# A change to a kernel

A Trainium2 kernel in raw Bass. Each change is traced through the code before it is run; then its result is given, and at the end why.

## The inputs

From the reference program:

~~~python
D_MODEL = 1024
BATCH = 1
SEQ = 128
DEPTH = 2
DEC_BATCH = 1
DEC_SEQ = 512
PAST_LEN = 128
F32 = jnp.float32
GRID_W = 64
POS_BASE = 10000.0
N_DIR = 2
N_EVEN = (DEPTH + 1) // 2
N_ODD = DEPTH // 2
N_MOD = 6
CHUNK = 64
SHORT_CONV = 3
NORM_EPS = 1e-6
A_HEAD_DIM = 128
A_WIDTH = D_MODEL // 2
A_HEADS = A_WIDTH // A_HEAD_DIM
A_FGATE_LO = 3.0
A_FGATE_HI = 6.0
A_COLS = (A_WIDTH, A_WIDTH, A_WIDTH, A_WIDTH, 2 * N_DIR * A_HEADS)
A_IN = sum(A_COLS)
B_HEAD_DIM = 64
B_WIDTH = D_MODEL // 2
B_HEADS = B_WIDTH // B_HEAD_DIM
B_DECAY_RANK = 64
B_AAA_RANK = 64
B_GATE_RANK = 128
B_DECAY_SCALE = 0.606531
B_W0_LO = -6.5
B_W0_HI = -1.5
B_LN_EPS = 64e-5
B_COLS = (B_WIDTH, B_WIDTH, B_WIDTH, N_DIR * B_DECAY_RANK, B_AAA_RANK, B_GATE_RANK)
B_IN = sum(B_COLS)
EVEN_IN = A_IN + B_IN
C_INNER = 2 * D_MODEL
C_HEAD_DIM = 64
C_HEADS = C_INNER // C_HEAD_DIM
C_GROUPS = 8
C_STATE = 128
C_BC = C_GROUPS * C_STATE
C_XBC = C_INNER + 2 * C_BC
ODD_IN = sum(ODD_COLS)
~~~

The reference program's inputs, by name, type and shape:

~~~text
x_prompt: float32 [1, 128, 1024]
x_sample: float32 [1, 512, 1024]
state_mlstm_c: float32 [1, 1, 2, 4, 128, 128]
state_mlstm_n: float32 [1, 1, 2, 4, 128]
state_mlstm_m: float32 [1, 1, 2, 4]
state_rwkv: float32 [1, 1, 2, 8, 64, 64]
state_ssd: float32 [1, 1, 2, 32, 64, 128]
c: float32 [1, 1024]
c_ctx: float32 [1024]
mod_w: float32 [2, 1024, 6144]
mod_b: float32 [2, 6144]
norm_w: float32 [2, 2, 1024]
ffn_w_in: float32 [2, 1024, 5632]
ffn_w_out: float32 [2, 2816, 1024]
ev_w_in: float32 [1, 1024, 3920]
ev_a_conv_w: float32 [1, 3, 1024]
ev_a_conv_b: float32 [1, 1024]
ev_a_gate_b: float32 [1, 2, 2, 4]
ev_a_norm_w: float32 [1, 512]
ev_b_mu: float32 [1, 1856]
ev_b_w0: float32 [1, 2, 512]
ev_b_w_up: float32 [1, 2, 64, 512]
ev_b_a0: float32 [1, 512]
ev_b_a_up: float32 [1, 64, 512]
ev_b_g_up: float32 [1, 128, 512]
ev_b_k_k: float32 [1, 512]
ev_b_k_a: float32 [1, 512]
ev_b_u: float32 [1, 2, 512]
ev_b_ln_w: float32 [1, 512]
ev_b_ln_b: float32 [1, 512]
ev_w_out: float32 [1, 1024, 1024]
od_w_in: float32 [1, 1024, 6208]
od_conv_w: float32 [1, 3, 4096]
od_conv_b: float32 [1, 4096]
od_dt_bias: float32 [1, 2, 32]
od_a_log: float32 [1, 2, 32]
od_d: float32 [1, 32]
od_norm_w: float32 [1, 2048]
od_w_out: float32 [1, 2048, 1024]
final_norm_w: float32 [1024]
~~~

## The kernel

This version passes the check below. Parts that the changes do not touch are left out, as marked.

~~~python
from contextlib import ExitStack, contextmanager
import concourse.bass as bass
from concourse import mybir
ALU = mybir.AluOpType
ACT = mybir.ActivationFunctionType
AX_X = mybir.AxisListType.X
F32 = mybir.dt.float32
P = 128
DM = 1024
KD = DM // P
LATN, CTXN = 512, 128
T = LATN + CTXN
LAT, CTX = slice(0, LATN), slice(LATN, T)
PAD = 644
PLAT, PCTX = slice(1, 1 + LATN), slice(LATN + 2, LATN + 2 + CTXN)
NCH = T // P
CT = NCH - 1
# ... lines 18 to 26 left out
R64 = 64
def chunk(c):
    return slice(c * P, (c + 1) * P)
def pchunk(c):
    a = 1 + c * P if c < CT else PCTX.start
    return slice(a, a + P)
def p64(c):
    a = 1 + c * R64 if c < 8 else PCTX.start + (c - 8) * R64
# ... lines 35 to 41 stand in the diff
C_POSC = C_POSR + 4 * 8
NCONST = C_POSC + 4 * 64
V_MODB, V_NORM = 0, 96
V_CW, V_CB, V_AN, V_MU, V_W0, V_A0, V_KK, V_KA, V_U, V_LW, V_LB, V_FIN = (
    128, 152, 160, 164, 179, 187, 191, 195, 199, 207, 211, 215)
V_OCW, V_OCB = 256, 352
V_ONW, V_C, V_N = 384, 400, 416
NVT = 4
class Count:
# ... lines 51 to 55 left out
    def done(self, ins):
        ins.then_inc(self.sem, 1)
        self.next()
@contextmanager
def turns(eng, n, counts):
    start = [c.n for c, _ in counts]
# ... lines 62 to 71 left out
def _build(ctx, nc, a, outs):
    V, A, E = nc.vector, nc.scalar, nc.tensor
    def sb(name, shape):
        return ctx.enter_context(nc.sbuf_tensor(name, shape, F32))
    def sem(name):
        return ctx.enter_context(nc.semaphore(name))
    const = sb("const", [P, NCONST])
# ... lines 79 to 85 stand in the diff
    posr = const[:, C_POSR:C_POSC].rearrange("p (f r) -> p f r", f=4)
    posc = const[:, C_POSC:NCONST].rearrange("p (f r) -> p f r", f=4)
    vec = sb("vec", [P, NVT * P])
    mod = sb("mod", [P, 96, 2])
    x = sb("x", [P, KD, T])
    ring = sb("ring", [P, 4, KD, P])
    amp = sb("amp", [P, KD, 2])
    rstd = sb("rstd", [P, T])
# ... lines 94 to 100 stand in the diff
        n = 1
        for s in shape:
            n *= s
        v = arena[:, top[0]:top[0] + n]
        top[0] += n
        assert top[0] <= NAR, top[0]
        if len(shape) == 2:
            v = v.rearrange("p (a b) -> p a b", a=shape[0])
        elif len(shape) == 3:
            v = v.rearrange("p (a b c) -> p a b c", a=shape[0], b=shape[1])
        elif len(shape) == 4:
            v = v.rearrange("p (a b c d) -> p a b c d", a=shape[0], b=shape[1], c=shape[2])
        return v
    bank = ctx.enter_context(nc.psum_tensor("bank", [P, 8, 512], F32))
# ... lines 115 to 120 left out
    at_end = {e: sem(f"{e}_stage_end") for e in ("pe", "act", "dve")}
# ... lines 122 to 124 left out
    la, lv = Count(None, act_chain), Count(None, dve_chain)
    def fence(me):
        eng = eng_of[me]
        eng.drain().then_inc(at_end[me], 1)
        stage_no[me] += 1
        for e in at_end:
            eng.wait_ge(at_end[e], stage_no[me])
    nloads = [0]
    def load(dst, src):
        eng_of["act"].dma_start(dst, src).then_inc(loaded, 16)
        nloads[0] += 1
    nstores = [0]
    def store(dst, src):
        eng_of["act"].dma_start(dst, src).then_inc(stored, 16)
        nstores[0] += 1
    stages = []
    unit0, out0 = [0], [0]
    def fetch(sp, s, q, src, kt, cols):
        sp.wait_ge(unit_done, q * 4 + s + 1)
        sp.dma_start(ring[:, s, 0:kt, 0:cols], src).then_inc(w_ready[s], 16)
    def unit(s, q, pr, v, rhs, kt, m=P, first=True, last=True):
# ... lines 146 to 149 left out
        for k in range(kt):
            st, en = first and k == 0, last and k == kt - 1
            E.matmul(pair[pr][0:m, 0:LATN], ring[:, s, k, 0:m], rhs[:, k, LAT], start=st, stop=en)
            mm = E.matmul(pair[pr][0:m, LATN:T], ring[:, s, k, 0:m], rhs[:, k, CTX], start=st, stop=en)
# ... lines 154 to 156 left out
    def stage_load():
# ... lines 158 to 162 left out
        def act(act):
            load(const[:, :], a["consts"])
            act.wait_ge(c_s, 1)
            def put(row, src, n):
                t, r = row // P, row % P
                load(rows[r:r + n, t, :], src)
# ... lines 169 to 196 left out
            for e in range(2):
                A.activation(dsk[64 * e:64 * e + 64, :], d_all[64 * e:64 * e + 64, e::2], ACT.Copy)
# ... lines 199 to 201 left out
        def dve(dve):
# ... lines 203 to 205 left out
            lv.done(V.memset(rstd[:, :], 0.0))
            for f in range(KD):
                pr = pairs[f % 2]
                dve.wait_ge(x_s, f + 1)
                if f < 4:
                    pos = posr[:, f, :].unsqueeze(2).to_broadcast([P, 8, 64])
# ... lines 212 to 229 left out
    def stage_mod():
# ... lines 231 to 250 left out
        def act(act):
            with turns(act, 12, []) as i:
                for o in range(2):
                    act.wait_ge(unit_done, i * 8 + (u0 + 4 * o + 4 + 4))
                    A.activation(mod[:, bass.ds(i * 8 + 4 * o, 4), :], pair[o][:, 0:8].rearrange("p (n s) -> p n s", s=2),
                                 ACT.Copy).then_inc(psum_free[o], 1)
# ... lines 257 to 264 left out
    def stage_norm(src, dst, kt, scale_at, weight, shift_at, name):
        sq_s, ss_s, m_s, rt_s, h_s = (sem(f"{name}_{n}") for n in ("squares", "sum", "mean", "root", "scaled"))
        sq = dst if kt == KD else take(2, T)
        ring2 = 0 if kt == KD else 2
        def act(act):
            for k in range(kt):
                if ring2 and k >= 2:
                    act.wait_ge(ss_s, k - 1)
                A.activation(sq[:, k % 2 if ring2 else k, :], src[:, k, :], ACT.Square).then_inc(sq_s, 1)
# ... lines 274 to 282 left out
        def pe(pe):
            for k in range(kt):
                pe.wait_ge(sq_s, k + 1)
# ... lines 286 to 288 left out
        def dve(dve):
# ... lines 290 to 297 left out
            for k in range(kt):
                if scale_at is not None:
                    for s, c in ((1, LAT), (0, CTX)):
                        ins = V.scalar_tensor_tensor(dst[:, k, c], src[:, k, c], amp[:, k, s:s + 1], rstd[:, c],
                                                     ALU.mult, ALU.mult)
                else:
                    ins = V.scalar_tensor_tensor(dst[:, k, :], src[:, k, :], weight[:, k:k + 1], rstd[:, :],
                                                 ALU.mult, ALU.mult)
                ins.then_inc(h_s, 1)
        return pe, act, dve
    def stage_even_in(h, qk, vo, pb, gates):
# ... lines 309 to 333 left out
        def act(act):
            q = u0 // 4
            def evac(i, q, s, tile, dst, padded):
                unit_wait(act, i + q, s)
                if padded:
                    A.activation(dst[:, tile, PLAT], pair[s % 2][:, LAT], ACT.Copy)
                    A.activation(dst[:, tile, PCTX], pair[s % 2][:, CTX], ACT.Copy).then_inc(psum_free[s % 2], 1)
                else:
                    A.activation(dst[:, tile, :], pair[s % 2][:, 0:T], ACT.Copy).then_inc(psum_free[s % 2], 1)
# ... lines 343 to 356 left out
            A.activation(pb[0:64, 14, PCTX], pair[0][0:64, CTX], ACT.Copy).then_inc(psum_free[0], 1)
            unit_wait(act, q, 3)
            A.activation(gates[0:16, :], pair[1][0:16, 0:T], ACT.Copy).then_inc(psum_free[1], 1)
# ... lines 360 to 397 left out
    def stage_mlstm(qk, vo, gates, ha, out_c, out_n, out_m):
        gl_s, ga_s, tp_s, tc_s = sem("g_abs"), sem("g_ln"), sem("gate_products"), sem("gate_copies")
        both = take(4, 4, P)
# ... lines 401 to 406 left out
        ml, ms, me, dec, sc, wcol, tt = (take(2, NCH, 4) for _ in range(7))
# ... lines 408 to 426 left out
        def act(act):
# ... lines 428 to 435 left out
            for n, (c, d, k) in enumerate(order):
# ... lines 437 to 442 left out
                A.activation(fl(em), bank[:, 1, :], ACT.Exp, scale=-1.0).then_inc(q_s, 1)
                A.activation(fl(ee), fl(tmp), ACT.Exp, scale=-1.0).then_inc(e_s, 1)
# ... lines 445 to 520 left out
        def dve(dve):
# ... lines 522 to 561 left out
            lv.done(V.tensor_tensor(f2(dec), f2(tt), f2(me), ALU.subtract))
            lv.done(V.tensor_tensor(f2(sc), f2(ml), f2(me), ALU.subtract))
            lv.done(V.tensor_tensor(f2(wcol), f2(ecol), f2(ml), ALU.subtract))
# ... lines 565 to 573 left out
            for c in range(NCH):
                for n, buf in enumerate((ktok, vtok)):
# ... lines 576 to 582 left out
            for n, (c, d, k) in enumerate(order):
                lv.done(V.tensor_tensor(kw[:, :, :], ktok[:, c, :, :], wcol[:, d, c, :].unsqueeze(2).to_broadcast([P, 4, P]),
# ... lines 585 to 589 left out
                for h in range(4):
                    ins = V.tensor_scalar(tmp[:, h, :], bank[:, 0, h * P:(h + 1) * P], acol[:, d, c, h:h + 1], 0.0,
                                          ALU.subtract, ALU.max)
                ins.then_inc(rd_s, 1)
# ... lines 594 to 596 left out
                lv.done(V.tensor_tensor(ee[:, :, :], ee[:, :, :], mask[d].unsqueeze(1).to_broadcast([P, 4, P]), ALU.mult))
# ... lines 598 to 613 left out
                b4 = lambda v: v[:, d, c, :].unsqueeze(2).to_broadcast([P, 4, P + 1])
                for hh in range(2):
                    lv.done(V.tensor_tensor(ctmp[:, 2 * hh:2 * hh + 2, :],
                                            bank[:, 5 + hh, 0:2 * (P + 1)].rearrange("p (h t) -> p h t", h=2),
                                            sc[:, d, c, 2 * hh:2 * hh + 2].unsqueeze(2).to_broadcast([P, 2, P + 1]), ALU.mult))
# ... lines 619 to 632 left out
    def seen_first(order):
        out, seen = set(), set()
        for c, d, _ in order:
# ... lines 636 to 639 left out
    def stage_head_norm(y, onesm, n, eps, weight, bias, name, finish):
        s_s, x_s, v_s, r_s = (sem(f"{name}_{k}") for k in ("sum", "centred", "var", "root"))
        sq, rs = take(T), take(T)
# ... lines 643 to 657 left out
        def dve(dve):
            for j in range(4):
                t = y[:, j, :]
                dve.wait_ge(s_s, j + 1)
                lv.done(V.scalar_tensor_tensor(t, pairs[0][:, 0:T], -1.0 / n, t, ALU.mult, ALU.add))
# ... lines 663 to 665 left out
                lv.done(V.tensor_scalar(rs, pairs[1][:, 0:T], 1.0 / n, eps, ALU.mult, ALU.add))
                dve.sem_inc(x_s, 1)
                dve.wait_ge(r_s, j + 1)
                lv.done(V.reciprocal(rs, rs))
                lv.done(V.scalar_tensor_tensor(t, t, weight[:, j:j + 1], rs, ALU.mult, ALU.mult))
                if bias is not None:
                    lv.done(V.tensor_scalar(t, t, bias[:, j:j + 1], None, ALU.add))
                finish(dve, j)
# ... lines 674 to 680 stand in the diff
        pad2 = ((LAT, PLAT), (CTX, PCTX))
        def act(act):
            act.dma_start(wup, a["ev_b_w_up"][0].rearrange("d r n -> (d r) n")).then_inc(l_s, 16)
            act.dma_start(aup[0:64, :], a["ev_b_a_up"][0]).then_inc(l_s, 16)
            A.activation(pb[:, 12, 1:643], pb[:, 12, 1:643], ACT.Tanh)
            A.activation(pb[:, 13, 1:643], pb[:, 13, 1:643], ACT.Sigmoid).then_inc(t_s, 1)
            n = 0
            for j in range(4):
                for kind in range(3):
                    act.wait_ge(p_s, n + 1)
                    src = pair[n % 2][:, 0:T]
                    if kind == 0:
                        ins = A.activation(av[:, j, :], src, ACT.Sigmoid, bias=col(V_A0 + j))
                    else:
                        ins = A.activation(ld[:, kind - 1, j, :], src, ACT.Sigmoid, bias=col(V_W0 + 4 * (kind - 1) + j))
                    ins.then_inc(c_s, 1)
# ... lines 697 to 700 left out
        def pe(pe):
# ... lines 702 to 704 left out
            for j in range(4):
                for kind in range(3):
# ... lines 707 to 709 left out
                    r = (pb[0:64, 14], pb[0:64, 12], pb[64:128, 12])[kind]
# ... lines 711 to 719 left out
        def dve(dve):
            for j in range(4):
                for c, pc in pad2:
                    lv.done(V.tensor_scalar(kk[:, j, c], pb[:, 4 + j, pc], col(V_KK + j), None, ALU.mult))
                lv.done(V.tensor_tensor(tmp[:, 0, :], kk[:, j, :], kk[:, j, :], ALU.mult))
                dve.sem_inc(n_s, 1)
                dve.wait_ge(p_s, 12 + j + 1)
                lv.done(V.tensor_copy(tmp[:, 1, :], pairs[2][:, 0:T]))
# ... lines 728 to 731 left out
                lv.done(V.tensor_tensor(kk[:, j, :], kk[:, j, :], tmp[:, 1, :], ALU.mult))
            dve.wait_ge(c_s, 12)
            for j in range(4):
                lv.done(V.tensor_scalar(tmp[:, 0, :], av[:, j, :], -1.0, col(V_KA + j), ALU.add, ALU.mult))
                for c, pc in pad2:
                    lv.done(V.scalar_tensor_tensor(pb[:, 4 + j, pc], tmp[:, 0, c], 1.0, pb[:, 4 + j, pc],
                                                   ALU.add, ALU.mult))
                lv.done(V.tensor_tensor(av[:, j, :], av[:, j, :], kk[:, j, :], ALU.mult))
                for d in range(2):
                    lv.done(V.tensor_scalar(ld[:, d, j, :], ld[:, d, j, :], -DECAY, None, ALU.mult))
                    lv.done(V.tensor_tensor_scan(cum[:, d, j, :], rst, ld[:, d, j, :], 0.0, ALU.mult, ALU.add))
                c64 = lambda v: v[:, 1, j, :].rearrange("p (c t) -> p c t", t=R64)
                end = c64(cum)[:, :, R64 - 1:R64]
# ... lines 745 to 763 stand in the diff
        two = lambda name: [sem(f"rw_{name}_{d}") for d in "fb"]
# ... lines 765 to 771 stand in the diff
        flat = lambda v: v.rearrange("p j t -> p (j t)")
        steps = [(8, 9)] + [(9, 8)] + [(k, 7 - k) for k in range(8)]
        def gcol(d, j):
            return bank[:, 4 * d + j // 2, (j % 2) * 192:(j % 2) * 192 + 192]
        def vcol(d, j):
# ... lines 777 to 782 stand in the diff
                    mm = E.matmul(out[h, j, :], lhs[h, j, :], rhs[h, j, :], start=True, stop=True)
            return mm
        def act(act):
            for dd in range(2):
                for e in range(2):
                    act.dma_start(sin[e * 64:e * 64 + 64, dd], a["state_rwkv"][0, 0, dd].rearrange(
# ... lines 789 to 795 stand in the diff
                exps(0, d)
            for n in range(len(steps)):
                for l in range(1, 6):
                    for d in range(2):
                        if l == 1 and n + 1 < len(steps):
                            act.wait_ge(x_s[d], n + 1)
# ... lines 802 to 807 stand in the diff
                        for e in range(2):
                            store(out_s[0, 0, dd].rearrange("(j e) v k -> e v j k", e=2)[e],
                                  U[e * 64:e * 64 + 64, dd])
                    act.wait_ge(stored, 16 * nstores[0])
                    act.sem_inc(ld_s, 1)
        def pe(pe):
            pe.wait_ge(ld_s, 64)
            for d in range(2):
                for h in hp:
                    for j in js:
                        mm = E.matmul(wb[d][h, j, :], sin[h, d, j, :], i64[h, :], start=True, stop=True)
            mm.then_inc(io_s, 1)
            for n, cc in enumerate(steps):
                more = 1 if n > 1 else 0
                for d in range(2):
                    if n == 0:
                        pe.wait_ge(sc_s[d], 1)
                    pe.wait_ge(x_s[d], n + 1)
                    for h in hp:
                        for j in js:
                            E.matmul(vcol(d, j)[h], pb[h, 8 + j, p64(cc[d])], i64[h, :], start=True, stop=True)
# ... lines 829 to 852 stand in the diff
                            E.matmul(wb[d][h, j, :], pri[h, d, j, 0:64], S[h, d, j, :], start=True, stop=False)
                            mm = E.matmul(wb[d][h, j, :], gk[h, d, j, 0:64], vt[h, d, j, :], start=False, stop=True)
# ... lines 855 to 861 stand in the diff
                        for j in js:
                            o = xb[d][h, 0, j, :]
                            E.matmul(o, gk[h, d, j, 128:192], vt[h, d, j, :], start=True, stop=False)
                            E.matmul(o, gb[h, d, j, 128:192], U[h, d, j, :], start=False, stop=True)
                            o = xb[d][h, 1, j, :]
                            E.matmul(o, S[h, d, j, :], pri[h, d, j, 64:128], start=True, stop=False)
                            E.matmul(o, vt[h, d, j, :], gk[h, d, j, 64:128], start=False, stop=False)
                            mm = E.matmul(o, U[h, d, j, :], gb[h, d, j, 64:128], start=False, stop=True)
                    mm.then_inc(sq_s[d], 1)
                if n == 1:
                    for d in range(2):
                        pe.wait_ge(sc_s[d], 4 * n + 5)
                        for h in hp:
                            for j in js:
                                mm = E.matmul(wb[d][h, j, :], S[h, d, j, :], i64[h, :], start=True, stop=True)
                    mm.then_inc(io_s, 1)
        def dve(dve):
            dve.wait_ge(io_s, 1)
            sav = rwkv_saved
            for d in range(2):
# ... lines 882 to 887 stand in the diff
            def factors(n, d):
                c = steps[n][d]
# ... lines 890 to 896 stand in the diff
                V.tensor_copy(dend[:, d, :].unsqueeze(2), e2[:, d, :, e:e + 1]).then_inc(x_s[d], 1)
            def grams(dst, d, v):
                for half in range(2):
                    src = bank[:, d * 4 + half, 0:384].rearrange("p (j m t) -> p j m t", j=2, m=3)
                    V.tensor_tensor(dst[:, d, 2 * half:2 * half + 2, 0:128].rearrange("p j (m t) -> p j m t", m=2),
                                    src[:, :, 0:2, :], mk[:, d, :, :].unsqueeze(1).to_broadcast([P, 2, 2, R64]), ALU.mult)
                    if v:
                        V.tensor_copy(vt[:, d, 2 * half:2 * half + 2, :],
# ... lines 905 to 913 stand in the diff
                for d in range(2):
# ... lines 915 to 941 stand in the diff
                for d in range(2):
                    dve.wait_ge(sq_s[d], 3 * n + 2)
                    V.tensor_scalar(U[:, d], wb[d], -1.0, None, ALU.mult).then_inc(sc_s[d], 1)
                for d in range(2):
                    dve.wait_ge(sq_s[d], 3 * n + 3)
                    if n == 1:
                        dve.wait_ge(sc_s[d], 4 * n + 3)
                    lv.done(V.tensor_tensor(S[:, d], S[:, d], xb[d][:, 0], ALU.add))
                    V.tensor_tensor(S[:, d], S[:, d], dend[:, d, :].unsqueeze(2).to_broadcast([P, 4, R64]),
                                    ALU.mult).then_inc(sc_s[d], 1)
                    t = slice(cc[d] * R64, cc[d] * R64 + R64)
                    if cc[d] in seen:
                        V.tensor_tensor(y[:, :, t], y[:, :, t], xb[d][:, 1], ALU.add).then_inc(sc_s[d], 1)
                    else:
                        V.tensor_copy(y[:, :, t], xb[d][:, 1]).then_inc(sc_s[d], 1)
                        seen.add(cc[d])
                    if n + 1 < len(steps):
                        dve.wait_ge(sc_s[d], 4 * n + 5 + (1 if n > 1 else 0))
                        factors(n + 1, d)
                if n == 1:
                    dve.wait_ge(io_s, 2)
                    for d in range(2):
                        lv.done(V.tensor_copy(U[:, d], wb[d]))
# ... lines 965 to 971 stand in the diff
        l_s, t_s, p_s, d_s = (sem(f"ro_{k}") for k in ("weights", "products_in", "products", "read"))
        def act(act):
            act.dma_start(gup, a["ev_b_g_up"][0]).then_inc(l_s, 16)
        def pe(pe):
            pe.wait_ge(l_s, 16)
            for j in range(4):
# ... lines 978 to 980 left out
                for c, pc in ((LAT, PLAT), (CTX, PCTX)):
                    E.matmul(pairs[0][:, c], blk, tmp[:, j % 2, pc], start=True, stop=True)
                    mm = E.matmul(pairs[1][:, c], gup[:, j * P:(j + 1) * P], pb[:, 13, pc], start=True, stop=True)
                mm.then_inc(p_s, 1)
        def dve(dve):
            lv.done(V.tensor_tensor(u, vec[:, V_U:V_U + 4], vec[:, V_U + 4:V_U + 8], ALU.add))
            for j in range(4):
                w = tmp[:, j % 2, 1:643]
                lv.done(V.tensor_scalar(w, pb[:, j, 1:643], u[:, j:j + 1], None, ALU.mult))
                lv.done(V.tensor_tensor(w, w, pb[:, 4 + j, 1:643], ALU.mult))
                dve.sem_inc(t_s, 1)
                dve.wait_ge(p_s, j + 1)
                for c, pc in ((LAT, PLAT), (CTX, PCTX)):
                    lv.done(V.tensor_tensor(t2[:, c], pb[:, 8 + j, pc], pairs[0][:, c], ALU.mult))
                lv.done(V.tensor_tensor(y[:, j, :], y[:, j, :], t2, ALU.add))
                lv.done(V.tensor_tensor(y[:, j, :], y[:, j, :], pairs[1][:, 0:T], ALU.mult))
                dve.sem_inc(d_s, 1)
        return pe, act, dve
    def stage_out(rhs, w, split, gate_at):
# ... lines 1000 to 1006 left out
        def fetches(sp):
            with sp.Fori(0, 8 // per) as i:
                for n in range(nu):
                    o, m = n // len(split), n % len(split)
                    fetch(sp, n % 4, i * (nu // 4) + (u0 // 4 + n // 4),
# ... lines 1012 to 1018 left out
        def dve(dve):
            with turns(dve, 8 // per, []) as i:
                for o in range(per):
                    n = o * len(split) + len(split) - 1
                    unit_wait(dve, i * (nu // 4) + (u0 // 4 + n // 4), n % 4)
                    for s, c in ((1, LAT), (0, CTX)):
                        xt = x[:, bass.ds(i * per + o, 1), c].rearrange("p o t -> p (o t)")
                        g = mod[:, bass.ds(i * per + (gate_at + o), 1), s:s + 1].rearrange("p o t -> p (o t)")
                        ins = V.scalar_tensor_tensor(xt, pair[o % 2][:, c], g, xt, ALU.mult, ALU.add)
                    ins.then_inc(psum_free[o % 2], 1)
        return pe, (lambda act: None), dve, fetches
    def stage_ffn_in(h, hid, w, name):
        gs = take(2, T)
# ... lines 1032 to 1036 left out
        def fetches(sp):
            with sp.Fori(0, KF // 2) as i:
                for s in range(4):
                    fetch(sp, s, i + u0 // 4, wv[:, :, bass.ds(i * (2 * P) + ((s // 2) * P + (s % 2) * FFN), P)], KD, P)
# ... lines 1041 to 1044 left out
        def act(act):
            with turns(act, KF // 2, []) as i:
                for m in range(2):
                    unit_wait(act, i + u0 // 4, 2 * m)
                    act.wait_ge(f_s, i * 2 + (m + 1))
                    A.activation(gs[:, m, :], pair[0][:, 0:T], ACT.Silu).then_inc(psum_free[0], 1)
                    act.drain().then_inc(g_s, 1)
        def dve(dve):
            dve.sem_inc(f_s, 2)
            with turns(dve, KF // 2, []) as i:
                for m in range(2):
# ... lines 1056 to 1058 left out
                    V.tensor_tensor(t, gs[:, m, :], pair[1][:, 0:T], ALU.mult).then_inc(psum_free[1], 1)
# ... lines 1060 to 1071 left out
    def stage_dt(h, dtc, cumc, dece, cdec, scratch):
        wd = take(KD, 64)
        r = take(6, T)
        crow = take(T)
        dac = take(NCH, 64)
        tot = take(NCH, 64)
        l_s, p_s, v_s, e_s = (sem(f"dt_{k}") for k in ("weights", "products", "steps", "exp"))
        def act(act):
            act.dma_start(wd[:, :, :], a["od_w_in"][0].rearrange("(k p) n -> p k n", p=P)[:, :, 6144:6208]).then_inc(l_s, 16)
            A.activation(small[0:64, 11:12], small[0:64, 2:3], ACT.Exp)
            act.wait_ge(v_s, 1)
            A.activation(r[0:64, 1, :], r[0:64, 1, :], ACT.Exp, scale=-1.0).then_inc(e_s, 1)
# ... lines 1084 to 1086 left out
            A.activation(dece[:, :, :], dece[:, :, :], ACT.Exp)
            A.activation(cdec[:, :, :], tot[:, :, :], ACT.Exp)
            act.wait_ge(l_s, 32)
        def pe(pe):
# ... lines 1091 to 1101 left out
            for c in range(NCH):
                for d, tri in enumerate((upper, lower)):
# ... lines 1104 to 1109 left out
        def dve(dve):
            R = lambda n: r[0:64, n, :]
            dve.wait_ge(p_s, 1)
            lv.done(V.tensor_scalar(R(0), pairs[0][0:64, 0:T], small[0:64, 1:2], None, ALU.add))
# ... lines 1114 to 1127 left out
            lv.done(V.tensor_copy(crow[0:64, :], pairs[2][0:64, 0:T]))
# ... lines 1129 to 1132 left out
            lv.done(V.tensor_tensor(dece[:, :, :], tot[:, :, :], cumc[:, :, :], ALU.subtract))
            dve.sem_inc(v_s, 1)
        return pe, act, dve
    def stage_ssd(h, yb, dtc, cumc, dece, cdec, scratch, dsk, out_s):
        raw = take(4, PAD)
        tmp = take(2, PAD)
        zb = [take(2, T) for _ in range(2)]
        xc = [take(4, T) for _ in range(2)]
        xt = take(NCH, 3 * P)
        cumb = [take(4, P) for _ in range(4)]
        ee, cw = ([take(4, P) for _ in range(2)] for _ in range(2))
# ... lines 1144 to 1150 stand in the diff
             "step_done", "state_turned", "state_copied", "cb", "cb_copied", "final_state", "final_turned",
             "final_copied", "state_out", "gated"))
        ci_s = [sem(f"ssd_cum_in{n}") for n in range(4)]
        u0, v0 = unit0[0], out0[0]
        unit0[0] += 48
# ... lines 1156 to 1170 left out
        def at(g, k, c=0):
            i, b = g
            return k * b + c if i is None else i * (2 * k) + (k * b + c)
# ... lines 1174 to 1178 left out
        def q_of(g, m):
            n = 6 * g[1] + m
            return n // 4 + u0 // 4 if g[0] is None else g[0] * 3 + (n // 4 + u0 // 4)
        def fetches(sp):
            def group(g):
                for m in range(6):
                    b, st = cols[m]
                    fetch(sp, slot_of(g, m), q_of(g, m), w[:, :, bass.ds(at(g, st, b), P)], KD, P)
            group((None, 0))
            with sp.Fori(0, 3) as i:
# ... lines 1189 to 1200 left out
        def act(act):
            cs_d = scratch.rearrange("(d g h) t -> d g h t", d=2, g=NG)
            st_d = a["state_ssd"][0, 0].rearrange("d (g a e) p n -> d g (e p) a n", g=NG, a=2)
            so_d = out_s[0, 0].rearrange("d (g a e) p n -> d g (e p) a n", g=NG, a=2)
# ... lines 1205 to 1210 left out
            def load_state(g):
                for d in range(2):
                    act.dma_start(sin[:, d, :, :], st_d[d, bass.ds(at(g, 1), 1), :, :, :].rearrange("g q a n -> q (g a) n")
                                  ).then_inc(si_s, 16)
            def evac(g, m):
                n = 6 * g[1] + m
                unit_wait(act, q_of(g, m), slot_of(g, m))
                src, free = pair[n % 2], psum_free[n % 2]
                if m >= 4:
                    A.activation(zb[par(g)][:, m - 4, :], src[:, 0:T], ACT.Silu).then_inc(free, 1)
                    return
                A.activation(raw[:, m, PLAT], src[:, LAT], ACT.Copy)
                A.activation(raw[:, m, PCTX], src[:, CTX], ACT.Copy).then_inc(free, 1)
# ... lines 1224 to 1240 left out
            def exps(g, n, more):
# ... lines 1242 to 1245 left out
                A.activation(ee[k % 2][:, :, :], ee[k % 2][:, :, :], ACT.Exp)
                A.activation(cw[k % 2][:, :, :], cumb[k % 4][:, :, :], ACT.Exp).then_inc(ex_s, 1)
# ... lines 1248 to 1251 left out
            def body(g, more):
                exps(g, 0, more)
                for n in range(NS):
                    if n + 1 < NS:
                        exps(g, n + 1, more)
                    if n == 3 and more:
                        act.wait_ge(sc_s, at(g, 1, 1))
                        load_state(nxt(g))
                    if n == 5:
                        act.wait_ge(ft_s, at(g, 1, 1))
                        act.wait_ge(so_s, at(g, 32, 32))
                        A.activation(so.rearrange("p d a n -> p (d a n)"), bank[:, 7, :], ACT.Copy).then_inc(fc_s, 1)
                        act.wait_ge(fc_s, at(g, 1, 2))
                        for dd in range(2):
                            act.dma_start(so_d[dd, bass.ds(at(g, 1), 1), :, :, :].rearrange("g q a n -> q (g a) n"),
                                          so[:, dd, :, :]).then_inc(so_s, 16)
# ... lines 1268 to 1277 left out
        def pe(pe):
            def half(g, m, hh):
# ... lines 1280 to 1285 left out
                for k in range(4 * hh, 4 * hh + 4):
                    st, en = k == 0, k == KD - 1
# ... lines 1288 to 1341 left out
        def dve(dve):
# ... lines 1343 to 1352 left out
            def prepare(g, n):
                c, d = order[n]
                k = 10 * g[1] + n
                dve.wait_ge(ci_s[k % 4], (k // 4 + 1) * 16 if g[0] is None else g[0] * 80 + (k // 4 + 1) * 16)
                for hh in range(4):
                    sc1 = cumc[:, c, bass.ds(at(g, 4, 32 * d + hh), 1)]
                    ins = V.tensor_scalar(ee[k % 2][:, hh, :], cumb[k % 4][:, hh, :], sc1, 0.0, ALU.subtract, ALU.min)
                ins.then_inc(ar_s, 1)
                x4 = xt[:, c, 0:256].rearrange("p (h q) -> p h q", h=4)
                b64 = lambda v: hs(v, g, c, d).unsqueeze(2).to_broadcast([P, 4, 64])
                lv.done(V.tensor_tensor(dx[k % 2][:, :, :], x4, b64(dtc), ALU.mult))
                V.tensor_tensor(dxw[k % 2][:, :, :], dx[k % 2][:, :, :], b64(dece), ALU.mult)
            def weights(g, n):
# ... lines 1366 to 1368 left out
                V.tensor_tensor(ee[k % 2][:, :, :], ee[k % 2][:, :, :],
                                cbm[:, d, c, :].unsqueeze(1).to_broadcast([P, 4, P]), ALU.mult)
                V.tensor_tensor(cw[k % 2][:, :, :], cw[k % 2][:, :, :],
                                xc[par(g)][:, 3, chunk(c)].unsqueeze(1).to_broadcast([P, 4, P]), ALU.mult).then_inc(wt_s, 1)
            def finish(g, n):
# ... lines 1374 to 1377 left out
                if n >= 2:
                    lv.done(V.tensor_tensor(Sd, Sd, hs(cdec, g, c, d).unsqueeze(2).to_broadcast([P, 4, 64]), ALU.mult))
                for t in range(2):
                    yt = yb[:, bass.ds(at(g, 2, t), 1), chunk(c)].rearrange("p o t -> p (o t)")
# ... lines 1382 to 1394 left out
            def head():
                for c in (slice(0, 1), slice(LATN + 1, LATN + 2), slice(PCTX.stop, PAD)):
# ... lines 1397 to 1401 left out
            def body(g, more):
                dve.wait_ge(st_s, at(g, 1, 1))
                V.tensor_copy(S.rearrange("p d q -> p (d q)"), bank[:, 7, :]).then_inc(sc_s, 1)
# ... lines 1405 to 1410 left out
                for d in range(2):
                    mask = (upper, lower)[d]
                    V.tensor_tensor(cbm[:, d, 0:CT, :], bank[:, 6, :].rearrange("p (c t) -> p c t", c=CT),
                                    mask.unsqueeze(1).to_broadcast([P, CT, P]), ALU.mult)
                    ins = V.tensor_tensor(cbm[:, d, CT, :], bank[:, 4, 0:P], mask, ALU.mult)
                ins.then_inc(cc_s, 1)
# ... lines 1417 to 1424 left out
                for t in range(2):
                    yt = yb[:, bass.ds(at(g, 2, t), 1), :].rearrange("p o t -> p (o t)")
# ... lines 1427 to 1452 left out
    out_p, out_x, out_c, out_n, out_m, out_r, out_s = outs
    scratch = nc.dram_tensor("cumulative_decays", (64, T), F32, kind="Internal").ap()
    def region(*parts):
        mark = top[0]
        for make in parts:
            top[0] = mark
            stages.append(make())
        top[0] = mark
    region(stage_load)
    region(stage_mod)
    cat = take(KD, T)
    base = top[0]
    nw = lambda l, n: vec[:, V_NORM + 16 * l + 8 * n:V_NORM + 16 * l + 8 * n + 8]
    region(lambda: stage_norm(x, cat, KD, 8, nw(0, 0), 0, "n1"))
    pb = take(15, PAD)
    after_pb = top[0]
    qk, vo, gates = take(8, PAD), take(8, T), take(T)
    region(lambda: stage_even_in(cat, qk, vo, pb, gates),
           lambda: stage_conv(qk, vo, pb),
           lambda: stage_mlstm(qk, vo, gates, cat[:, 0:4, :], out_c, out_n, out_m),
# ... lines 1473 to 1482 stand in the diff
           lambda: stage_rwkv_out(pb, yb))
    region(lambda: stage_out(cat, a["ev_w_out"][0], (8,), 16))
    def ffn(l):
        top[0] = base
        region(lambda: stage_norm(x, cat, KD, 48 * l + 32, nw(l, 1), 48 * l + 24, f"f{l}"))
        hid = take(KF, T)
        region(lambda: stage_ffn_in(cat, hid, a["ffn_w_in"][l], f"ffn{l}"),
# ... lines 1490 to 1492 left out
    region(lambda: stage_norm(x, cat, KD, 48 + 8, nw(1, 0), 48, "n3"))
    yc = take(KC, T)
    dtc, cumc, dece, cdec = (take(NCH, 64) for _ in range(4))
    region(lambda: stage_dt(cat, dtc, cumc, dece, cdec, scratch),
           lambda: stage_ssd(cat, yc, dtc, cumc, dece, cdec, scratch, dsk, out_s))
    region(lambda: stage_norm(yc, yc, KC, None, vec[:, V_ONW:V_ONW + KC], None, "n4"),
           lambda: stage_out(yc, a["od_w_out"][0], (8, 8), 48 + 16))
    top[0] = base
    ffn(1)
    region(lambda: stage_norm(x, cat, KD, None, vec[:, V_FIN:V_FIN + KD], None, "n5"),
           lambda: stage_store(cat, out_p, out_x))
    block = ctx.enter_context(nc.Block())
# ... lines 1505 to 1511 stand in the diff
        eng_of["act"] = la.eng = act
        for st in stages:
            st[1](act)
            fence("act")
    @block.vector
    def _(dve):
        eng_of["dve"] = lv.eng = dve
# ... lines 1519 to 1524 stand in the diff
        pe.sem_inc(unit_done, 4)
        for p in range(2):
            pe.sem_inc(psum_free[p], 1)
        for st in stages:
            st[0](pe)
            fence("pe")
# ... lines 1531 to 1541 left out
def _constants():
# ... lines 1543 to 1546 left out
    c[:, C_ONE:C_ONE + P] = 1
    c[:, C_UP:C_UP + P] = i[:, None] <= i[None, :]
    c[:, C_LO:C_LO + P] = i[:, None] >= i[None, :]
    c[:, C_BLK:C_BLK + P] = i[:, None] // 64 == i[None, :] // 64
    s, t = (i % 64)[:, None], np.arange(64)[None, :]
    for d in range(2):
# ... lines 1553 to 1560 stand in the diff
    c[:, C_RST:C_RST + T] = (np.arange(T) % 64 != 0)[None]
    nf = DM // 4
    freq = np.exp(-np.log(10000.0).astype(np.float32) * np.arange(nf, dtype=np.float32) / nf)
    for f in range(8):
        fr = freq[(f % 2) * P:(f % 2 + 1) * P][:, None]
        fn = np.sin if f % 4 < 2 else np.cos
# ... lines 1567 to 1571 left out
def kernel(**inputs):
# ... lines 1573 to 1583 left out
    for i, (shape, dtype) in enumerate(_OUTS):
        dt = _mybir.dt.from_np(_np.dtype(dtype))
        outs.append(nc.dram_tensor(f"out_{i}_dram", shape, dt, kind="ExternalOutput").ap())
# ... lines 1587 to 1589 left out
~~~

## The check

Each version is built for the chip and then run in the instruction-level simulator with its race detector on. The run must end, and the outputs must be finite and agree with the reference within bounds. A version can fail by a data race, a semaphore race, a deadlock, NaN or inf, wrong values, a read of memory that it has not written, or a refusal by the build. The simulator fills memory that was never written with NaN and refuses most reads of bytes that still belong to an earlier tile.

## Change 1, to the kernel above

~~~diff
--- before.py
+++ after.py
@@ -35,7 +35,7 @@
     return slice(a, a + R64)
 C_ID, C_ONE, C_UP, C_LO, C_BLK = 0, 128, 256, 384, 512
 C_LVL = 640
-C_MK = C_LVL + 2 * 6 * 64
+C_MK = C_LVL + 2 * 6 * 128
 C_I64 = C_MK + 2 * 2 * 64
 C_RST = C_I64 + 64
 C_POSR = C_RST + T
@@ -79,7 +79,7 @@
     ident, ones = const[:, C_ID:C_ID + P], const[:, C_ONE:C_ONE + P]
     upper, lower = const[:, C_UP:C_UP + P], const[:, C_LO:C_LO + P]
     blk = const[:, C_BLK:C_BLK + P]
-    lvl = const[:, C_LVL:C_MK].rearrange("p (d l t) -> p d l t", d=2, l=6)
+    lvl = const[:, C_LVL:C_MK].rearrange("p (d l e t) -> p d l e t", d=2, l=6, e=2)
     mk = const[:, C_MK:C_I64].rearrange("p (d m t) -> p d m t", d=2, m=2)
     i64 = const[:, C_I64:C_RST]
     rst = const[:, C_RST:C_POSR]
@@ -94,7 +94,7 @@
     small = sb("small", [P, 16])
     cs_T = sb("cs_T", [P, KD, 2])
     dsk = sb("dsk", [P, KC])
-    NAR = 39000
+    NAR = 38300
     arena = sb("arena", [P, NAR])
     top = [0]
     def take(*shape):
@@ -674,7 +674,8 @@
         return pe, act, dve
     def finish_mlstm(ha, vo):
         return lambda dve, j: lv.done(V.tensor_tensor(ha[:, j, :], ha[:, j, :], vo[:, 4 + j, :], ALU.mult))
-    def stage_rwkv_in(pb, kk, av, ld, cum):
+    def stage_rwkv_in(pb, kk, av, cum):
+        ld = take(2, 4, T)
         wup, aup = take(512), take(512)
         tmp = take(2, T)
         p_s, c_s, n_s, t_s, l_s = (sem(f"ri_{k}") for k in ("products", "copied", "norm", "exp", "weights"))
@@ -745,19 +746,18 @@
                 lv.done(V.tensor_copy(tmp[:, 0, 0:10].unsqueeze(2), end))
                 lv.done(V.tensor_tensor(cum[:, 1, j, :], ld[:, 1, j, :], cum[:, 1, j, :], ALU.subtract))
                 lv.done(V.tensor_tensor(c64(cum), c64(cum), tmp[:, 0, 0:10].unsqueeze(2).to_broadcast([P, 10, R64]), ALU.add))
-                for d in range(2):
-                    lv.done(V.tensor_tensor(ld[:, d, j, :], cum[:, d, j, :], ld[:, d, j, :], ALU.subtract))
         return pe, act, dve
-    def stage_rwkv(pb, kk, av, ex, cum, y, out_s):
+    def stage_rwkv(pb, kk, av, cum, y, out_s):
         pri = take(2, 4, 3 * R64)
         bb, kb = take(2, 4, R64), take(2, 4, R64)
         e4 = lambda v: v.rearrange("p (d j t) -> p d j t", d=2, j=4)
-        e1, e2, e3 = e4(pb[:, 12, 0:512]), e4(pb[:, 14, 0:512]), e4(rstd[:, 0:512])
+        e2, e3 = e4(pb[:, 12, 0:512]), e4(pb[:, 14, 0:512])
         gb, gk = take(2, 4, 3 * R64), take(2, 4, 3 * R64)
         vt = take(2, 4, R64)
-        et = take(2, 4, R64)
-        M, MT, W = (take(2, 4, R64) for _ in range(3))
-        Z, U = W, et
+        M, MT, W, U = (take(2, 4, R64) for _ in range(4))
+        Z = W
+        et = [take(2, 4, P) for _ in range(2)]
+        MTd, Wd = take(2, 4, P), take(2, 4, P)
         S = take(2, 4, R64)
         dend = take(2, 4)
         sin = pri[:, :, :, 0:R64]
@@ -765,7 +765,8 @@
         ex_s, x_s = two("exp"), two("factors")
         g_s, gc_s, lw_s, lc_s, sq_s, sc_s = (two(k) for k in (
             "grams", "grams_copied", "level", "level_copied", "seq", "seq_copied"))
-        wc_s = two("w_copied")
+        lx_s, lw5_s = two("m_w"), two("inverse_done")
+        wc_s, et_s = two("w_copied"), two("level_blocks")
         ld_s, io_s = sem("rw_state_in"), sem("rw_state_turned")
         hp = (slice(0, 64), slice(64, 128))
         js = range(4)
@@ -777,6 +778,13 @@
             return bank[:, 4 * d + j // 2, 384 + (j % 2) * 64:384 + (j % 2) * 64 + 64]
         wb = [bank[:, 4 * d + 2, 0:256].rearrange("p (j t) -> p j t", j=4) for d in range(2)]
         xb = [bank[:, 4 * d + 3, :].rearrange("p (m j t) -> p m j t", m=2, j=4) for d in range(2)]
+        hd = (slice(0, 64), slice(64, 128))
+        def products2(out, lhs, rhs):
+            for j in js:
+                mm = E.matmul(out[:, j, :], lhs[:, j, :], rhs[:, j, :], start=True, stop=True)
+            return mm
+        def gT(d):
+            return xb[d][:, 1]
         def products(out, lhs, rhs):
             for h in hp:
                 for j in js:
@@ -789,7 +797,6 @@
                         "(j e) v k -> e v j k", e=2)[e]).then_inc(ld_s, 16)
             def exps(n, d):
                 t = slice(steps[n][d] * R64, steps[n][d] * R64 + R64)
-                A.activation(e1[:, d], ex[:, d, :, t], ACT.Exp)
                 A.activation(e2[:, d], cum[:, d, :, t], ACT.Exp)
                 A.activation(e3[:, d], cum[:, d, :, t], ACT.Exp, scale=-1.0).then_inc(ex_s[d], 1)
             for d in range(2):
@@ -802,6 +809,9 @@
                             exps(n + 1, d)
                         act.wait_ge(lw_s[d], 11 * n + 2 * l)
                         A.activation(W[:, d], wb[d], ACT.Copy).then_inc(wc_s[d], 1)
+                        for e in range(2):
+                            ins = A.activation(Wd[hp[e], d, :, hd[e]], wb[d][hp[e]], ACT.Copy)
+                        ins.then_inc(wc_s[d], 1)
                 if n == 1:
                     for dd in range(2):
                         act.wait_ge(sc_s[dd], 4 * 2 + 2)
@@ -829,24 +839,30 @@
                             mm = E.matmul(gcol(d, j)[h], bb[h, d, j, :], pri[h, d, j, :], start=True, stop=True)
                     mm.then_inc(g_s[d], 1)
                 for d in range(2):
-                    pe.wait_ge(lc_s[d], 12 * n + 1)
-                    products(wb[d], et[:, d], M[:, d]).then_inc(lw_s[d], 1)
+                    pe.wait_ge(et_s[d], 6 * n + 1)
                     pe.wait_ge(gc_s[d], 2 * n + 1)
+                    products2(wb[d], et[0][:, d], M[:, d]).then_inc(lw_s[d], 1)
                     for h in hp:
                         for j in js:
                             mm = E.matmul(gcol(d, j)[h], kb[h, d, j, :], pri[h, d, j, :], start=True, stop=True)
                     mm.then_inc(g_s[d], 1)
                 for l in range(1, 6):
                     for d in range(2):
-                        pe.wait_ge(lc_s[d], 12 * n + 2 * l)
-                        products(wb[d], et[:, d], M[:, d]).then_inc(lw_s[d], 1)
+                        pe.wait_ge(et_s[d], 6 * n + l + 1)
+                        pe.wait_ge(lc_s[d], 10 * n + max(2 * l - 1, 2))
+                        products2(wb[d], et[l % 2][:, d], M[:, d]).then_inc(lw_s[d], 1)
                     for d in range(2):
-                        pe.wait_ge(wc_s[d], 5 * n + l)
                         if l < 5:
-                            products(xb[d][:, 0], MT[:, d], W[:, d])
-                        products(xb[d][:, 1], W[:, d], MT[:, d]).then_inc(lw_s[d], 1)
+                            pe.wait_ge(wc_s[d], 10 * n + 2 * l - 1)
+                            pe.wait_ge(lc_s[d], 10 * n + 2 * l)
+                            products2(xb[d][:, 0], MTd[:, d], W[:, d]).then_inc(lx_s[d], 1)
+                    for d in range(2):
+                        pe.wait_ge(wc_s[d], 10 * n + 2 * l)
+                        if l == 5:
+                            pe.wait_ge(lc_s[d], 10 * n + 2 * l)
+                        products2(gT(d), Wd[:, d], MT[:, d]).then_inc(lw_s[d], 1)
                 for d in range(2):
-                    pe.wait_ge(lc_s[d], 12 * n + 12)
+                    pe.wait_ge(lw5_s[d], n + 1)
                     pe.wait_ge(gc_s[d], 2 * n + 2)
                     for h in hp:
                         for j in js:
@@ -855,7 +871,7 @@
                     mm.then_inc(sq_s[d], 1)
                 for d in range(2):
                     pe.wait_ge(sc_s[d], 4 * n + 2 + more)
-                    products(wb[d], MT[:, d], Z[:, d]).then_inc(sq_s[d], 1)
+                    products2(wb[d], MTd[:, d], Z[:, d]).then_inc(sq_s[d], 1)
                 for d in range(2):
                     pe.wait_ge(sc_s[d], 4 * n + 3 + more)
                     for h in hp:
@@ -882,6 +898,8 @@
                 lv.done(V.tensor_copy(sav[:, d], wb[d]))
                 lv.done(V.memset(flat(S[:, d]), 0.0))
                 lv.done(V.tensor_copy(pri[:, d, :, 128:192], i64.unsqueeze(1).to_broadcast([P, 4, R64])))
+                lv.done(V.memset(MTd[:, d], 0.0))
+                lv.done(V.memset(Wd[:, d], 0.0))
                 dve.sem_inc(sc_s[d], 1)
             seen = set()
             ib = i64.unsqueeze(1).to_broadcast([P, 4, R64])
@@ -890,7 +908,11 @@
                 t, tp = slice(c * R64, c * R64 + R64), p64(c)
                 e = R64 - 1 if d == 0 else 0
                 dve.wait_ge(ex_s[d], n + 1)
-                V.tensor_tensor(pri[:, d, :, 0:64], e1[:, d], kk[:, :, t], ALU.mult)
+                lo, hi, edge = ((0, 63, 0), (1, 64, 63))[d]
+                sh = 1 - lo
+                V.tensor_tensor(pri[:, d, :, sh:sh + 63], e2[:, d, :, lo:hi], kk[:, :, t.start + sh:t.start + sh + 63],
+                                ALU.mult)
+                V.tensor_copy(pri[:, d, :, edge:edge + 1], kk[:, :, t.start + edge:t.start + edge + 1])
                 V.tensor_tensor(bb[:, d], e3[:, d], av[:, :, t], ALU.mult)
                 V.tensor_tensor(pri[:, d, :, 64:128], e2[:, d], pb[:, 0:4, tp], ALU.mult)
                 V.tensor_tensor(kb[:, d], e3[:, d], pb[:, 4:8, tp], ALU.mult)
@@ -905,9 +927,14 @@
                                       bank[:, d * 4 + half, 384:512].rearrange("p (j t) -> p j t", j=2))
                     ins = V.tensor_copy(dst[:, d, 2 * half:2 * half + 2, 128:192], src[:, :, 2, :])
                 return ins
-            def level(d, l):
-                return V.tensor_tensor(et[:, d], gb[:, d, :, 0:64],
-                                       lvl[:, d, l, :].unsqueeze(1).to_broadcast([P, 4, R64]), ALU.mult)
+            def transposed(d, src, op):
+                for e in range(2):
+                    o = MTd[hp[e], d, :, hd[e]]
+                    if op is None:
+                        ins = V.tensor_copy(o, src[hp[e]])
+                    else:
+                        ins = V.tensor_tensor(o, o, src[hp[e]], op)
+                return ins
             for d in range(2):
                 factors(0, d)
             for n, cc in enumerate(steps):
@@ -915,27 +942,31 @@
                     dve.wait_ge(g_s[d], 2 * n + 1)
                     V.tensor_copy(M[:, d], ib)
                     grams(gb, d, True).then_inc(gc_s[d], 1)
-                    dve.wait_ge(gc_s[d], 2 * n + 1)
-                    level(d, 0).then_inc(lc_s[d], 1)
-                    dve.wait_ge(lc_s[d], 12 * n + 1)
-                    lv.done(V.tensor_tensor(MT[:, d], M[:, d], et[:, d], ALU.subtract))
                 for d in range(2):
+                    dve.wait_ge(et_s[d], 6 * n + 1)
+                    for e in range(2):
+                        lv.done(V.tensor_tensor(MT[hp[e], d], M[hp[e], d], et[0][hp[e], d, :, hd[e]], ALU.subtract))
+                    lv.done(transposed(d, MT[:, d], None))
                     dve.wait_ge(lw_s[d], 11 * n + 1)
-                    V.tensor_tensor(M[:, d], M[:, d], wb[d], ALU.subtract)
-                    level(d, 1).then_inc(lc_s[d], 1)
+                    V.tensor_tensor(M[:, d], M[:, d], wb[d], ALU.subtract).then_inc(lc_s[d], 2)
                 for d in range(2):
                     dve.wait_ge(g_s[d], 2 * n + 2)
                     grams(gk, d, False).then_inc(gc_s[d], 1)
                 for l in range(1, 6):
                     for d in range(2):
+                        if l < 5:
+                            dve.wait_ge(lx_s[d], 4 * n + l)
+                            dve.wait_ge(lc_s[d], 10 * n + 2 * l)
+                            V.tensor_tensor(M[:, d], M[:, d], xb[d][:, 0], ALU.subtract).then_inc(lc_s[d], 1)
+                    for d in range(2):
                         dve.wait_ge(lw_s[d], 11 * n + 2 * l + 1)
-                        dve.wait_ge(lc_s[d], 12 * n + 2 * l)
                         if l < 5:
-                            V.tensor_tensor(M[:, d], M[:, d], xb[d][:, 0], ALU.subtract)
-                            V.tensor_tensor(MT[:, d], MT[:, d], xb[d][:, 1], ALU.subtract).then_inc(lc_s[d], 1)
-                            level(d, l + 1).then_inc(lc_s[d], 1)
+                            V.tensor_tensor(MT[:, d], MT[:, d], gT(d), ALU.subtract)
+                        ins = transposed(d, gT(d), ALU.subtract)
+                        if l < 5:
+                            ins.then_inc(lc_s[d], 1)
                         else:
-                            V.tensor_tensor(MT[:, d], MT[:, d], xb[d][:, 1], ALU.subtract).then_inc(lc_s[d], 2)
+                            ins.then_inc(lw5_s[d], 1)
                 for d in range(2):
                     dve.wait_ge(sq_s[d], 3 * n + 1)
                     V.tensor_copy(Z[:, d], wb[d]).then_inc(sc_s[d], 1)
@@ -965,7 +996,22 @@
                         lv.done(V.tensor_copy(S[:, d], sav[:, d]))
                         dve.sem_inc(sc_s[d], 1)
                     dve.wait_ge(ld_s, 65)
-        return pe, act, dve
+        def pool(pool):
+            for d in range(2):
+                pool.wait_ge(sc_s[d], 1)
+            for n in range(len(steps)):
+                for l in range(6):
+                    for d in range(2):
+                        pool.wait_ge(gc_s[d], 2 * n + 1)
+                        if l == 2:
+                            pool.wait_ge(lc_s[d], 10 * n + 2)
+                        if l > 2:
+                            pool.wait_ge(lw_s[d], 11 * n + 2 * (l - 2))
+                        nc.gpsimd.tensor_tensor(et[l % 2][:, d].rearrange("p j (e t) -> p j e t", e=2),
+                                                gb[:, d, :, 0:64].unsqueeze(2).to_broadcast([P, 4, 2, R64]),
+                                                lvl[:, d, l].unsqueeze(1).to_broadcast([P, 4, 2, R64]), ALU.mult
+                                                ).then_inc(et_s[d], 1)
+        return pe, act, dve, (lambda sp: None), pool
     rwkv_saved = sb("rwkv_saved", [P, 2, 4, R64])
     def stage_rwkv_out(pb, y):
         gup, u, tmp, t2 = take(512), take(4), take(2, PAD), take(T)
@@ -1144,7 +1190,8 @@
         dx, dxw = ([take(4, 64) for _ in range(2)] for _ in range(2))
         cbm = take(2, NCH, P)
         S, sfin = take(2, 256), take(2, 256)
-        sin, so = take(2, 2, P), take(2, 2, P)
+        sin = take(2, 2, P)
+        so = rstd[:, 0:4 * P].rearrange("p (d e n) -> p d e n", d=2, e=2)
         (si_s, rw_s, cv_s, sl_s, tu_s, tc_s, ar_s, ex_s, wt_s, pr_s, us_s, st_s, sc_s, cb_s, cc_s, sf_s, ft_s, fc_s,
          so_s, z_s) = (sem(f"ssd_{n}") for n in (
              "state_in", "raw", "convolved", "silu", "turned", "turned_copied", "arg", "exp", "weighted", "products",
@@ -1473,10 +1520,10 @@
            lambda: stage_head_norm(cat[:, 0:4, :], ones, P, EPS, vec[:, V_AN:V_AN + 4], None, "ha",
                                    finish_mlstm(cat[:, 0:4, :], vo)))
     top[0] = after_pb
-    kk, av, ld, cum = take(4, T), take(4, T), take(2, 4, T), take(2, 4, T)
+    kk, av, cum = take(4, T), take(4, T), take(2, 4, T)
     yb = cat[:, 4:8, :]
-    region(lambda: stage_rwkv_in(pb, kk, av, ld, cum),
-           lambda: stage_rwkv(pb, kk, av, ld, cum, yb, out_r))
+    region(lambda: stage_rwkv_in(pb, kk, av, cum),
+           lambda: stage_rwkv(pb, kk, av, cum, yb, out_r))
     top[0] = after_pb
     region(lambda: stage_head_norm(yb, blk, 64, LN_EPS, vec[:, V_LW:V_LW + 4], vec[:, V_LB:V_LB + 4], "hb",
                                    lambda dve, j: None),
@@ -1505,7 +1552,7 @@
     @block.sync
     def _(sp):
         for st in stages:
-            if len(st) == 4:
+            if len(st) > 3:
                 st[3](sp)
     @block.scalar
     def _(act):
@@ -1519,6 +1566,13 @@
         for st in stages:
             st[2](dve)
             fence("dve")
+    @block.gpsimd
+    def _(pool):
+        for n, st in enumerate(stages):
+            if len(st) > 4:
+                for e in at_end:
+                    pool.wait_ge(at_end[e], n)
+                st[4](pool)
     @block.tensor
     def _(pe):
         eng_of["pe"] = pe
@@ -1553,8 +1607,9 @@
         ss, tt = (s, t) if d == 0 else (63 - s, 63 - t)
         for l in range(6):
             b = 2 ** l
-            at = C_LVL + (d * 6 + l) * 64
-            c[:, at:at + 64] = (tt // b == ss // b + 1) & ((tt // b) % 2 == 1)
+            at = C_LVL + (d * 6 + l) * 128
+            for e in range(2):
+                c[e * 64:e * 64 + 64, at + e * 64:at + e * 64 + 64] = ((tt // b == ss // b + 1) & ((tt // b) % 2 == 1))[e * 64:e * 64 + 64]
         c[:, C_MK + d * 128:C_MK + d * 128 + 64] = ss < tt
         c[:, C_MK + d * 128 + 64:C_MK + d * 128 + 128] = ss <= tt
     c[:, C_I64:C_I64 + 64] = s == t
~~~

### Trace

1. The hunks in order.
- `C_MK` grows to `C_LVL + 2 * 6 * 128`; `lvl` gains a dimension `e`; `_constants` fills two diagonal blocks.
- `NAR` goes from 39000 to 38300.
- `ld` moves inside `stage_rwkv_in`, and the subtraction that made `ex` is deleted.
- `stage_rwkv` loses `e1`. It gains `et` (two buffers), `MTd`, `Wd`, a separate `U`, and semaphores `lx_s`, `lw5_s`, `et_s`.
- `products2` and `gT` (returning `xb[d][:, 1]`) appear. ACT writes `Wd` as well as `W`.
- The PE level loop splits into three d-loops. `factors` shifts `e2`, `level` moves to a `pool` program, and the DVE loop splits likewise.
- `so` becomes a view of `rstd`. A gpsimd block is added and `len(st) > 3` replaces `== 4`.

2. Is there SBUF space? `NCONST`: 640 + 1536 = 2176, +256 = 2432, +64 = 2496, +640 = 3136, +32 = 3168, +256 = 3424 words, 13696 B. Adding vec 2048, mod 768, x 20480, ring 16384, amp 64, rstd 2560, small 64, cs_T 64, dsk 64 (16 words from `KC` as used with C_INNER 2048), arena 153200 and rwkv_saved 2048 gives 211440 B. The Trainium skill gives about 208 KiB usable. About 1,400 B remain over the printed tensors; the net growth is 272 B.

3. Does the smaller arena hold? `after_pb` = 5120 + 9660 = 14780. kk, av, cum end at 25020. In `stage_rwkv`: pri 26556, bb/kb 27580, gb/gk 30652, vt 31164, M/MT/W/U 33212, et 35260, MTd/Wd 37308, S 37820, dend 37828. That is below 38300. `stage_rwkv_in` reaches 25020 + 5120 + 1024 + 1280 = 32444. The printed takes of `stage_ssd` start at 16640 and reach 38040 without `so`. The full takes of mlstm are left out, so its total cannot be formed.

4. Is the shifted exponential right? For d=0, `(0, 63, 0)` gives sh=1: pri[1..63] = e2[0..62]*kk[1..63], and pri[0]=kk[0]. That is the exclusive prefix. For d=1, `(1, 64, 63)` gives pri[0..62] = e2[1..63]*kk[0..62] and pri[63]=kk[63], the exclusive suffix, because cum[1] is ld − cum + end. It equals the old exp(cum − ld).

5. Are the 128-wide products equivalent? The mask is set only where partition block and column block agree, so `et` is block diagonal. `MTd` and `Wd` are zeroed before `sc_s` reaches 1, and only `[hp[e], d, :, hd[e]]` is written later. Each head therefore keeps its own 64×64 product. Pool waits `sc_s[d]` ≥ 1 and PE waits `et_s`, so the memsets precede both ACT's writes and PE's reads.

6. Do the counts match? Per n and d: `et_s` 6; `lw_s` 1 + 5·2 = 11; `lx_s` 4; `wc_s` 10; `lc_s` 2 + 4·2 = 10; `lw5_s` 1. For n=0, l=1: PE waits et_s 2 and lc_s 2, giving lw_s 2. ACT then raises wc_s to 1 and 2. PE's M product waits wc_s 1 and lc_s 2 and gives lx_s 1; the gT product waits wc_s 2 and gives lw_s 3. DVE raises lc_s to 3 and 4. For l=3: waits lc_s 5, then 6; lx_s 3; lw_s 7. For l=5: lc_s 9, wc_s 10, lc_s 10, lw_s 11, lw5_s 1. At n=9, l=5: lw_s 110, lw5_s 10. No wait is starved.

7. May Pool overwrite `et` early? At l=2 it reuses et[0]; `lc_s` ≥ 10n+2 follows both the l=0 product and DVE's `lv.done` reads of et[0]. At l=3, 4, 5 it waits lw_s 11n+2, 4, 6, the products that read the same buffer two levels earlier. In the next n, `gc_s` 2n+3 comes after DVE has waited lw_s 11n+11. DVE's rewriting of `gb` is likewise behind PE's wait for et_s 6n+6. All operands are SBUF, which GPSIMD can access.

8. Does the gpsimd block start in the right stage? It waits every `at_end[e]` ≥ n, and stage n starts after n fences. Pool is outside the fence, but PE consumes every `et_s` before its own fence, so nothing is outstanding.

9. `W`, `Wd`, `Z`: ACT's rewrite at level l waits lw_s 11n+2l, issued after the level l−1 products; the Trainium skill states that MATMULs complete in program order. DVE's `Z` follows sq_s 3n+1, behind wc_s 10n+10. `MTd` is rewritten in the next step only after sq_s 3n+2, its last product. These are ordered.

10. `so` in `rstd`: 512 of 640 words, and the flattening is contiguous. The norm that next writes `rstd` is past a fence; whether the last `so` store is awaited is in left-out lines and is not guessed.

11. Which PSUM banks does the new split touch? `xb[d]` is the whole of bank 4d+3, so `xb[d][:, 0]` (columns 0–255) and `gT(d)` (columns 256–511) share that bank. Formerly both products were issued before one `lw_s` increment, and DVE read both halves after it. Now DVE does `dve.wait_ge(lx_s[d], 4 * n + l)` and then reads `xb[d][:, 0]` for the M update, while PE goes on to `products2(gT(d), Wd[:, d], MT[:, d])`.

12. Is that read ordered before the gT write by anything? For n=0, l=1, d=0, PE's gT waits only `wc_s[0]` ≥ 2. ACT raises it after `lw_s[0]` ≥ 2 and its copies; neither depends on DVE's M update. The increment that marks the M read finished is `lc_s` = 3, and PE first waits for it in level 2. The l<5 wait of `lc_s` ≥ 2l was met before the M update (2 at l=1). So DVE reads bank 3 on all quadrants while PE may write bank 3 on all quadrants; d=1 does the same in bank 7, where only the gT(0) matmuls lie between. It repeats for l=1..4 in all ten steps.

13. Do disjoint columns excuse it? The Trainium skill's PSUM page says a TensorE write and a VectorE read on the same bank and quadrant collide even at disjoint columns, with no arbitration. The opposite direction, next level's xb[0] write against the gT read, is closed by `lc_s` 10n+2l. ACT's reads of wb are in bank 4d+2, clear of this.

14. Weighing: arithmetic, counts and buffer reuse hold. The remaining fault is the unordered PE write and DVE read of one PSUM bank, met at the first step's level 1. The doubt is whether the detector judges by bank or by bytes, since the bytes are disjoint and the values would be right. The forecast is a data race of the bank-conflict kind.

Verdict before the run: it fails with a data race (chance of passing: 36 in 100).

### Result

The version failed with a data race.

~~~text
PsumBankConflict: PSUM bank conflict (core 0): PE WRITE(bank) and the earlier DVE READ(bank) both use PSUM bank 3, partitions 0-31, and nothing orders them: the earlier instruction is DVE instruction #515 and engine PE is only synchronized with DVE instructions through #506.
Prior Instruction I-3890 : DVE TensorTensor wait:S[rw_level_copied_f]>=2 out=[dt.float32@arena_set+31164:[[38300, 128], [1, 256]]] in=[dt.float32@arena_set+31164:[[38300, 128], [1, 256]], dt.float32@bank_set+1536:[[4096, 128], [1, 256]]] op=AluOpType.subtract  update:S[rw_level_copied_f]++1
Current Instruction I-10113 :  PE Matmult wait:S[rw_w_copied_f]>=2 out=[dt.float32@bank_set+1792:[[4096, 128], [1, 64]]] in=[dt.float32@arena_set+31676:[[38300, 128], [1, 64]], dt.float32@arena_set+36284:[[38300, 128], [1, 128]]] start_tensor_calc=True stop_tensor_calc=True tile_size=(128, 128) tile_position=(0, 0) 
~~~

## Trying a fix

Step 12 found this fault: bank 3 is `xb[0]`; the DVE read at 1536 is its first half, under `rw_level_copied_f` >= 2, and the PE write at 1792 is `gT(0)`, under `rw_w_copied_f` >= 2. A separate bank for `gT` keeps the overlap.

~~~diff
--- before.py
+++ after.py
@@ -785,5 +785,5 @@
             return mm
         def gT(d):
-            return xb[d][:, 1]
+            return bank[:, 4 * d, 0:256].rearrange("p (j t) -> p j t", j=4)
         def products(out, lhs, rhs):
             for h in hp:
@@ -861,4 +861,6 @@
                         if l == 5:
                             pe.wait_ge(lc_s[d], 10 * n + 2 * l)
+                        if l == 1:
+                            pe.wait_ge(gc_s[d], 2 * n + 2)
                         products2(gT(d), Wd[:, d], MT[:, d]).then_inc(lw_s[d], 1)
                 for d in range(2):
~~~

The M read stays in bank 4d+3 while `gT` goes to bank 4d. Its gram reads end at `gc_s` 2n+2, now awaited at level 1; DVE raises that before its level loop, so no cycle arises. Later rewrites follow `lc_s` 10n+2l, and the next step's grams follow `lw5_s`. No space or count changes. A pass is likely; the remaining risk is a fault the first race hid, as in `so` within `rstd`. Chance of passing: 85 in 100.

The patched version passed the check.

The run confirms that `gT` in bank 4d, with the `gc_s` wait at l=1, removes the conflict and shows no second fault; the patched version was not run on a chip. The patch cures the fault for both `d` through one function. It keeps the M update free to overlap the `gT` product, and gives up only a level-1 `gT` product that could start before DVE has copied the `gk` grams.

## Why change 1 failed

The kernel before the change issued both `xb` products before one `lw_s` increment, and DVE read both halves after it. That single count kept PE's second product ahead of the read.

The deciding rule is the check's bank-level judgement and the Trainium skill's PSUM page, which agree: a TensorE write and a VectorE read on one bank and quadrant collide even at disjoint columns. A chip is exposed to `PSUM_COLLISION` and wrong reads wherever the two overlap (not run).

The trace in hindsight. The forecast was right. Steps 11 and 12 decided it, and both hold: they name the pair of instructions and the missing order until level 2. Step 3's arena sums agree with the message's offsets.

The result settles step 14's doubt: for a TensorE write and a VectorE read in PSUM, the checker judges by bank and quadrant, not by bytes. The pass of the patched version bears out steps 5 to 9 in the simulator. Step 10 left the last `so` store to unprinted lines, and step 3 left the mlstm total open; the patched version changes neither and met no refusal.

To carry over. When one completion count over two matmul groups is split so that a reader starts after the first, check whether the second group writes the same PSUM bank and quadrant that the reader reads, and, if it does, what orders that write against the read; disjoint columns do not excuse it.
